# A change to a kernel

A Trainium2 kernel in raw Bass. Each change is traced through the code before it is run; then its result is given, and at the end why.

## The inputs

From the reference program:

~~~python
D_MODEL = 1024
BATCH = 1
SEQ = 256
DEPTH = 1
PLE_DIM = 256
EPS = 1e-6
GDN_HEADS = 8
GDN_DK = 128
GDN_DV = 128
GDN_CONV = 4
GDN_CHUNK = 64
GDN_QK = GDN_HEADS * GDN_DK
GDN_V = GDN_HEADS * GDN_DV
FOX_HEADS = 16
FOX_HD = 64
FOX_W = FOX_HEADS * FOX_HD
FOX_QBLOCK = 128
N_EXPERTS = 64
TOP_K = 8
D_EXPERT = 256
D_SHARED = 256
ROUTED_SCALE = 2.5
MOE_TOKEN_BLOCK = 128
IN_SPLITS = (2 * GDN_QK + GDN_V, GDN_V, GDN_HEADS, GDN_HEADS, 3 * FOX_W, FOX_HEADS, 2 * D_MODEL)
D_IN = 2 * GDN_QK + 2 * GDN_V + 2 * GDN_HEADS + 3 * FOX_W + FOX_HEADS + 2 * D_MODEL
kernel_name = 'hybrid_gdn_fox_moe_block'
_drawn_inputs = setup_inputs
def setup_inputs(seed: int = 0) -> dict:
    key = jax.random.key(seed)
    ks = jax.random.split(key, 32)
    f32 = jnp.float32
    L = DEPTH
    def nrm(k, shape, fan_in):
        return jax.random.normal(k, shape, f32) * (fan_in ** -0.5)
    def gain(k, shape):
        return 1.0 + 0.05 * jax.random.normal(k, shape, f32)
    dt = jnp.exp(jax.random.uniform(ks[5], (L, GDN_HEADS), f32, math.log(1e-3), math.log(0.1)))
    return {
        'x': jax.random.normal(ks[0], (BATCH, SEQ, D_MODEL), f32),
        'p': jax.random.normal(ks[1], (DEPTH, BATCH, SEQ, PLE_DIM), f32),
        'norm_mix': gain(ks[2], (L, D_MODEL)),
        'w_in': nrm(ks[3], (L, D_MODEL, D_IN), D_MODEL),
        'conv_w': nrm(ks[4], (L, GDN_CONV, 2 * GDN_QK + GDN_V), GDN_CONV),
        'a_log': jnp.log(jax.random.uniform(ks[6], (L, GDN_HEADS), f32, 1.0, 16.0)),
        'dt_bias': dt + jnp.log(-jnp.expm1(-dt)),
        'gdn_norm': gain(ks[7], (L, GDN_DV)),
        'fox_f_bias': 3.0 + 0.5 * jax.random.normal(ks[8], (L, FOX_HEADS), f32),
        'q_norm': gain(ks[9], (L, FOX_HD)),
        'k_norm': gain(ks[10], (L, FOX_HD)),
        'w_branch_gdn': nrm(ks[11], (L, GDN_V, D_MODEL), GDN_V),
        'w_branch_fox': nrm(ks[12], (L, FOX_W, D_MODEL), FOX_W),
        'w_out': nrm(ks[13], (L, D_MODEL, D_MODEL), D_MODEL),
        'norm_ffn': gain(ks[14], (L, D_MODEL)),
        'w_router': nrm(ks[15], (L, D_MODEL, N_EXPERTS), D_MODEL),
        'router_bias': 0.01 * jax.random.normal(ks[16], (L, N_EXPERTS), f32),
        'we_gate': nrm(ks[17], (L, N_EXPERTS, D_MODEL, D_EXPERT), D_MODEL),
        'we_up': nrm(ks[18], (L, N_EXPERTS, D_MODEL, D_EXPERT), D_MODEL),
        'we_down': nrm(ks[19], (L, N_EXPERTS, D_EXPERT, D_MODEL), D_EXPERT),
        'ws_gate': nrm(ks[20], (L, D_MODEL, D_SHARED), D_MODEL),
        'ws_up': nrm(ks[21], (L, D_MODEL, D_SHARED), D_MODEL),
        'ws_down': nrm(ks[22], (L, D_SHARED, D_MODEL), D_SHARED),
        'w_ple': nrm(ks[23], (L, PLE_DIM, D_MODEL), PLE_DIM),
        'ple_norm': gain(ks[24], (L, D_MODEL)),
        'ple_gate_norm': gain(ks[25], (L, D_MODEL)),
        'w_ple_gate': nrm(ks[26], (L, D_MODEL, D_MODEL), D_MODEL),
    }
def setup_inputs(seed=0):
    import zlib
    import numpy as np
    out = dict(_drawn_inputs(seed))
    spreads = {}
    factors = {'ple_norm': 3.012, 'ple_gate_norm': 7.603}
    for name, (base, spread) in spreads.items():
        noise = np.random.default_rng([zlib.crc32(name.encode()), seed]).standard_normal(out[name].shape)
        drawn = base * np.exp(spread * noise) if base else spread * noise
        out[name] = jnp.asarray(drawn.astype(out[name].dtype))
    for name, factor in factors.items():
        out[name] = (out[name] * factor).astype(out[name].dtype)
    return out
~~~

## The kernel

This version passes the check below. Parts that the changes do not touch are left out, as marked.

~~~python
from contextlib import ExitStack
import concourse.bass as bass
from concourse import mybir
P = 128
F32 = mybir.dt.float32
BF16 = mybir.dt.bfloat16
ALU = mybir.AluOpType
ACT = mybir.ActivationFunctionType
AX = mybir.AxisListType
S, D = 256, 1024
NT = S // P
KC = D // P
GH, DK = 8, 128
FH, FD = 16, 64
NE, TOPK, DE = 64, 8, 256
ROUTED_SCALE = 2.5
EPS = 1e-6
BLK = 32
# ... lines 19 to 21 left out
WT = 512
A_SLOTS = 3
CAP = 32
PAIRS = NE // 2
EW = KC * DE
PAIR_WORDS = 6 * EW
LOOKAHEAD = 4
SLOTS = 3
TURNS = tuple(len(range(i, PAIRS, SLOTS)) for i in range(SLOTS))
# ... lines 31 to 46 left out
LO, HI = slice(0, HC), slice(HC, KC)
# ... lines 48 to 102 left out
def program(nc, x, p, norm_mix, w_in, conv_w, a_log, dt_bias, gdn_norm, fox_f_bias, q_norm, k_norm,
# ... lines 104 to 106 left out
    with ctx:
# ... lines 108 to 111 left out
        bank = [ctx.enter_context(nc.psum_tensor(f"bank{i}", [P, 512], F32)) for i in range(8)]
# ... lines 113 to 123 left out
        rbias = sb("rbias", [P, NE])
        NX = NE + LOOKAHEAD
        posx = sb("posx", [P, NT, NX])
        gparts = sb("gparts", [P, NT, NX, 3], BF16)
        iota = sb("iota", [P, CAP])
        onehot = sb("onehot", [P, NT * 2 * CAP], BF16)
# ... lines 130 to 135 left out
        passes = sb("passes", [P, 3], mybir.dt.int32)
        gslot = sb("gslot", [P, 1])
        wsm = sb("wsm", [P, KC, 32])
        wrt = sb("wrt", [P, KC, NE])
        stat_used = [0]
        stat = sb("stat", [P, 1000])
        def stats(n):
            lo = stat_used[0]
            stat_used[0] += n
            assert stat_used[0] <= 1000
            return stat[:, lo:lo + n]
        A_WORDS = 45056
        arena = sb("arena", [P, A_WORDS])
        def at(lo, n):
            assert lo + n <= A_WORDS
            return arena[:, lo:lo + n]
# ... lines 152 to 156 left out
        def prob(lo, n=16):
            return at(lo, n * P).rearrange("p (b t) -> p b t", b=n)
# ... lines 159 to 191 left out
        ering = [at(lo, PAIR_WORDS) for lo in pair_at]
        gu_in = [r[:, 0:4 * EW].rearrange("p (m e w) -> p m e w", m=2, e=2) for r in ering]
        d_in = [r[:, 4 * EW:6 * EW].rearrange("p (e w) -> p e w", e=2) for r in ering]
        D0, D1, D2 = (lo + 4 * EW for lo in pair_at)
# ... lines 196 to 204 left out
        hid, sil = at(B0 + 7168, 256), at(B0 + 7424, 256)
        hidT = at(B0 + 7680, 256).rearrange("p (c t) -> p c t", c=2)
        spare = actT[:, :, :].rearrange("p c t -> p (c t)")
        spread = [spare[:, P // 2 * i:P // 2 * (i + 1)].bitcast(BF16) for i in range(SLOTS)]
        spread_last = spare[:, 256:256 + P]
# ... lines 210 to 221 left out
        GBLOCKS = ((0, 0, 0, WT), (0, 1, WT, D), (1, 1, WT, D), (1, 0, 0, S), (1, 0, S, WT))
# ... lines 223 to 228 left out
        def quarters(lo):
            return [at(lo + HC * P * i, HC * P).rearrange("p (c t) -> p c t", c=HC) for i in range(4)]
        left = [actT, oT, ofT, mixT]
        tok = [quarters(lo) for lo in (R1 + 4096, RZ, R1, 0)]
        wdif = [at(lo, HC * WT).rearrange("p (c n) -> p c n", c=HC) for lo in (R1, R1, TV, TPB, R1 + 2048, 2048)]
        holes = (RF + 1536, RF + 3840)
        m1 = [at(lo, WT) for lo in (R1 + 2048, R1 + 3072, holes[0], holes[0], R2 + 4096, TDT)]
        m5 = [at(lo, WT) for lo in (R1 + 2560, R1 + 3584, holes[1], holes[1], R2 + 4608, TDT + WT)]
# ... lines 237 to 275 left out
        gu_loaded = [sem(f"gu_loaded{i}") for i in range(SLOTS)]
        d_loaded = [sem(f"d_loaded{i}") for i in range(SLOTS)]
# ... lines 278 to 281 left out
        onehot_ready = sem("onehot_ready")
        xa_filled, xb_filled = sem("xa_filled"), sem("xb_filled")
        xa_ready, xb_ready = sem("xa_ready"), sem("xb_ready")
        place_filled, place_ready = sem("place_filled"), sem("place_ready")
        pgu_filled, psilu, phid_ready = sem("pgu_filled"), sem("psilu"), sem("phid_ready")
        phidT_filled, phidT_ready = sem("phidT_filled"), sem("phidT_ready")
        y_filled = [sem("y0_filled"), sem("y1_filled")]
        y_ready = [sem("y0_ready"), sem("y1_ready")]
        y_high, y_rest, y_mid, y_split = (sem(q) for q in ("y_high", "y_rest", "y_mid", "y_split"))
        last_spread = sem("last_spread")
        spread_made, place_half, iota_moved, gate_mask = (sem(q) for q in ("spread_made", "place_half", "iota_moved", "gate_mask"))
        added = sem("added")
# ... lines 294 to 328 left out
        def result(p, n, j):
            dst, lo = ((zs, 0), (merge, 0), (merge, D), (mix, 0), (mixf, 0))[p]
            return dst[:, n, lo + WT * j:lo + WT * j + WT]
# ... lines 332 to 355 left out
        fold32, fold64 = sb("fold32", [P, 32]), sb("fold64", [P, NE])
# ... lines 357 to 363 left out
        sg = smallw[:, 0:NT * NE].rearrange("p (n e) -> p n e", n=NT)
        sel = smallw[:, NT * NE:2 * NT * NE].rearrange("p (n e) -> p n e", n=NT)
        gates = gbT[:, 0:NT * NE].rearrange("p (n e) -> p n e", n=NT)
        chosen = gbT[:, NT * NE:2 * NT * NE].rearrange("p (n e) -> p n e", n=NT)
# ... lines 368 to 371 left out
        def _(sp):
# ... lines 373 to 408 left out
            sp.dma_start(rbias[:, :], router_bias.to_broadcast([P, NE])).then_inc(router_loaded, 16)
# ... lines 410 to 442 left out
            def load_pair(s, pick, done):
                sp.wait_ge(pgu_filled, done)
                load_gate_up(s, pick)
                sp.wait_ge(y_filled[1], done)
# ... lines 447 to 449 left out
            load_gate_up(0, slice(0, 2))
# ... lines 451 to 456 left out
            load_gate_up(1, slice(2, 4))
            wait_filled(sp, "wo.D")
            load_gate_up(2, slice(4, 6))
# ... lines 460 to 463 left out
            load_down(2, slice(4, 6))
            sp.wait_ge(sgw_read, 1)
            load_down(1, slice(2, 4))
# ... lines 467 to 471 left out
            load_down(0, slice(0, 2))
            with sp.Fori(0, PAIRS // SLOTS - 1) as k:
                for s in range(SLOTS):
                    load_pair(s, bass.ds(k * 6 + (6 + 2 * s), 2), k * SLOTS + (s + 1))
            for i in range(PAIRS // SLOTS * SLOTS, PAIRS):
                load_pair(i % SLOTS, slice(2 * i, 2 * i + 2), i - SLOTS + 1)
            sp.wait_ge(passes_ready, 1)
            np_sp = sp.value_load(passes[0:1, 0:1], min_val=1, max_val=P // CAP)
            with sp.If(np_sp > 1):
                with sp.Fori(1, np_sp) as r:
                    with sp.Fori(0, PAIRS // SLOTS) as k:
                        for s in range(SLOTS):
                            load_pair(s, bass.ds(k * 6 + 2 * s, 2), r * PAIRS + k * SLOTS + (s - 1))
                    for i in range(PAIRS // SLOTS * SLOTS, PAIRS):
                        load_pair(i % SLOTS, slice(2 * i, 2 * i + 2), r * PAIRS + (i - 1))
            sp.wait_ge(pgu_filled, sp.value_load(passes[0:1, 2:3], min_val=PAIRS - 2, max_val=PAIRS * (P // CAP) - 2))
            for j in range(2):
                sp.dma_start(wpg[j], w_ple_gate[0].rearrange("(c q) n -> q c n", q=P)[:, :, WT * j:WT * j + WT]).then_inc(wpg_loaded, 16)
            for i, (n, _, lo, hi) in enumerate(GBLOCKS):
                sp.wait_ge(out_ready, i + 1)
                sp.dma_start(out[0, n * P:(n + 1) * P, lo:hi], gt[:, n, lo:hi]).then_inc(out_stored, 16)
            sp.wait_ge(out_stored, 16 * len(GBLOCKS))
        @block.gpsimd
        def _(pool):
# ... lines 496 to 511 left out
            g.iota(iota[:, :], [[1, CAP]], base=0, channel_multiplier=0, allow_small_or_imprecise_dtypes=True).then_inc(consts, 1)
            og = own_gate[:, :].rearrange("p (b k) -> p b k", b=4)
            seq(select(og, ones[:, 0:12].rearrange("p (b k) -> p b k", b=4), ALU.is_ge, 0.0, 0, [[-CAP, 4], [0, 3]], 1))
            select(og, og, ALU.is_ge, 0.0, CAP - 1, [[CAP, 4], [0, 3]], -1).then_inc(gate_mask, 1)
# ... lines 516 to 566 left out
        def _(act):
# ... lines 568 to 573 left out
            def squares(k, src, junk, ready=None):
                for n in range(NT):
                    if ready is None:
# ... lines 577 to 580 left out
            def drain(name, dst, func=ACT.Copy, cols_used=512, **kw):
# ... lines 582 to 589 left out
            for c in range(4):
                ins = a.activation(actT[:, 4 + c, P:S], ps("xT.1.1")[:, c * P:c * P + P], ACT.Copy, scale=dve_cols[:, c:c + 1])
# ... lines 592 to 598 left out
            def turned(i):
                j, n = TQ_ORDER[i]
                nm = f"tq.{n}.{j}"
                if n == 1 or j > 1:
                    wait_filled(act, nm)
                    a.activation(qk[:, n, WT * j:WT * j + WT], ps(nm)[:, :], ACT.Copy).then_inc(tq_copied, 1)
# ... lines 605 to 607 left out
            for c in range(12):
# ... lines 609 to 612 left out
                a.activation(v, v, ACT.Silu).then_inc(conv_done, 1)
# ... lines 614 to 623 left out
            def halves(name, dst, lo, scale):
                wait_filled(act, name)
                for q in (0, 2 * BLK):
                    rows_ = slice(q + lo, q + lo + BLK)
                    ins = a.activation(dst(rows_, q), ps(name)[rows_, :].rearrange("p (b t) -> p b t", b=2 * GH), ACT.Copy, scale=scale)
                ins.then_inc(drained[place[name][0]], 1)
            def keep(p, i):
                act.wait_ge(half_filled, 3 * p + i + 1)
                a.activation((m1, m5)[i][p], ps(f"{PAIRED[p]}.{'AC'[i]}")[:, :], ACT.Copy).then_inc(kept, 1)
# ... lines 633 to 647 left out
            for j in range(2):
                hi = slice(2 * BLK, P)
                wait_filled(act, f"P6.{j}")
                a.activation(p6[hi, GH * j:GH * j + GH, :], ps(f"P6.{j}")[hi, :].rearrange("p (b t) -> p b t", b=GH), ACT.Copy).then_inc(drained[place[f"P6.{j}"][0]], 1)
            activate(Z_, ACT.Silu, 0, 0)
            for j in range(2):
                lo = slice(0, 2 * BLK)
                wait_filled(act, f"V6.{j}")
                a.activation(vi[lo, GH * j:GH * j + GH, 2 * BLK:P], ps(f"V6.{j}")[lo, :].rearrange("p (b t) -> p b t", b=GH), ACT.Copy, scale=-1.0).then_inc(drained[place[f"V6.{j}"][0]], 1)
            activate(Z_, ACT.Silu, 0, 1)
            for j in range(2):
                hs = slice(4 * j, 4 * j + 4)
# ... lines 660 to 662 left out
            for n, j in BLOCKS[2:]:
                activate(Z_, ACT.Silu, n, j)
# ... lines 665 to 728 left out
            keep(WO_, 1)
            squares(1, h, hn, (2, 4))
            def normed_columns(n):
                for j in range(2):
                    drain(f"hT.{n}.{j}", actT[:, 4 * j:4 * j + 4, n * P:n * P + P])
            def first_part(n):
                act.wait_ge(xn_ready, NT + 2 * n + 2)
                a.activation(hparts[:, 0, n, :], hn[:, n, :], ACT.Copy).then_inc(first_parts, 1)
            normed_columns(0)
            embedding(0, 1)
            first_part(0)
            embedding(1, 0)
            normed_columns(1)
            embedding(1, 1)
            first_part(1)
            drain("routerT", routerT, cols_used=S)
            drain("router", sg[:, :, :], ACT.Sigmoid, cols_used=P)
            def place_rows(n):
                for j in range(2):
                    act.wait_ge(rows_opened, 2 * n + j + 1)
                    a.activation(bank[2 * n + j][:, :], h[:, n, WT * j:WT * j + WT], ACT.Copy).then_inc(h_placed, 1)
            place_rows(0)
            def shared_silu(n):
                wait_filled(act, f"sh.{n}")
                a.activation(ssil[n], ps(f"sh.{n}")[:, 0:DE], ACT.Silu).then_inc(gu_silu, 1)
            def shared_columns(n):
                act.wait_ge(hidT_filled, n + 1)
                a.activation(shidT[n], bank[6 + n][:, 0:DE].rearrange("p (c t) -> p c t", c=2), ACT.Copy).then_inc(hidT_ready, 1)
            def gathered(t):
                act.wait_ge(xa_filled, t)
                a.activation(xg[:, 0:4, :], bank[5][:, :].rearrange("p (c s) -> p c s", c=4), ACT.Copy).then_inc(xa_ready, 1)
            shared_silu(0)
            place_rows(1)
            shared_columns(0)
            shared_silu(1)
# ... lines 764 to 782 stand in the diff
                act.wait_ge(hsum_right, n + 1)
                a.activation(hn[:, n, :], hsum[:, n, :], ACT.Square, accum_out=ss_x[2][:, n:n + 1]).then_inc(sumsq, 1)
            for i, (dst, b) in enumerate(((g1, 4), (g5, 6))):
                act.wait_ge(pg_filled, (1, 3)[i])
                a.activation(dst, bank[b][:, :], ACT.Copy).then_inc(gkept, 1)
            act.wait_ge(rinv_made, 3 * NT)
            for i, (n, _, lo, hi) in enumerate(GBLOCKS):
                act.wait_ge(gjoined, (1, 3, 5, 6, 7)[i])
                a.activation(gt[:, n, lo:hi], gt[:, n, lo:hi], ACT.Sigmoid, scale=rinv_x[2][:, n:n + 1]).then_inc(sg_ready, 1)
        @block.tensor
        def _(pe):
            t = nc.tensor
            def open_bank(name):
                b, turn = place[name]
                if turn > 0:
                    pe.wait_ge(drained[b], turn)
                return bank[b]
            def close(ins, name):
                ins.then_inc(filled[place[name][0]], 1)
            def transposes(name, srcs, rows_in=P):
                o = open_bank(name)
                for i, v in enumerate(srcs):
                    w = v.shape[1]
                    ins = t.transpose(o[0:w, i * P:i * P + rows_in], v, ident[0:rows_in, 0:rows_in])
                close(ins, name)
            def part_transposes(name, srcs):
                o = open_bank(name)[0:48, 0:P].bitcast(BF16)
                for i, v in enumerate(srcs):
                    ins = t.transpose(o[:, i * P:i * P + P], v.rearrange("p k b -> p (k b)"), identb[:, :])
                close(ins, name)
            def project(name, w, n, lhs=actT):
                o = open_bank(name)
                for c in range(KC):
                    ins = t.matmul(o[:, :], lhs[:, c, n * P:n * P + P], w[:, c, :], start=(c == 0), stop=(c == KC - 1))
                close(ins, name)
# ... lines 818 to 906 left out
            for c2 in range(12):
# ... lines 908 to 934 left out
                if c2 == 2:
# ... lines 936 to 938 left out
                    for k, m in enumerate((tri, ones)):
                        for n in range(NT):
                            lo = 48 * k + 24 * n
                            ins = t.matmul(o[:, lo:lo + 24], m[:, :], la[:, n, :], start=True, stop=True)
# ... lines 943 to 1053 left out
            def products(g):
                o = [open_bank(f"s.{2 * g + i}") for i in range(2)]
                for i in range(2):
                    hp = slice(FD * i, FD * i + FD)
                    t.matmul(o[i][:, 0:P], foxT[hp, g, 0:P], foxT[hp, 8 + g, 0:P], start=True, stop=True)
                for i in range(2):
                    hp = slice(FD * i, FD * i + FD)
# ... lines 1061 to 1074 left out
            for g in range(8):
# ... lines 1076 to 1092 left out
                for k, (lo, n) in enumerate(((0, 0), (P, 0), (P, 1))):
                    for i in range(2):
                        c = 2 * D + FD * (2 * g + i)
                        ins = t.matmul(o[FD * i:FD * i + FD, lo:lo + P], fox[:, n, c:c + FD], probsT[i][:, k * P:k * P + P],
# ... lines 1097 to 1142 left out
            for c in range(HC):
                for q in range(2):
                    ins = t.matmul(o[NE * q:NE * q + NE, 0:S], wrt[:, HC * q + c, :], actT[:, HC * q + c, :], start=(c == 0), stop=(c == HC - 1))
            close(ins, "routerT")
            pe.wait_ge(sgw_loaded, 16)
            def shared(n, w, lo, chunks=range(KC)):
                o = ps(f"sh.{n}")
                for c in chunks:
                    ins = t.matmul(o[:, lo:lo + DE], actT[:, c, n * P:n * P + P], w[:, c, :], start=(c == 0), stop=(c == KC - 1))
# ... lines 1152 to 1157 left out
            def shared_columns(n):
# ... lines 1159 to 1161 left out
            def shared_down(n):
                pe.wait_ge(hidT_ready, n + 1)
                for j in range(2):
                    for c in range(2):
                        ins = t.matmul(bank[2 * n + j][:, :], shidT[n][:, c, :], sdw[:, c, WT * j:WT * j + WT],
                                       start=False, stop=False, skip_group_check=True)
# ... lines 1168 to 1172 left out
            for n in range(NT):
                ins = t.matmul(o[:, NE * n:NE * n + NE], routerT[:, n * P:n * P + P], fold64[:, :], start=True, stop=True)
# ... lines 1175 to 1179 left out
            pe.wait_ge(onehot_ready, 1)
            o = open_bank("rank")
            t.matmul(o[:, 0:2 * NE], stri[:, :], chosen[:, :, :], start=True, stop=True)
            close(t.matmul(o[:, 2 * NE:4 * NE], ones[:, :], chosen[:, :, :], start=True, stop=True), "rank")
            shared(1, sgw, 0, range(4, KC)).then_inc(sgw_read, 1)
            pe.wait_ge(suw_loaded, 16)
            close(shared(0, suw, DE), "sh.0")
            shared(1, suw, DE, range(0, 4))
# ... lines 1188 to 1191 left out
            shared_columns(0)
            close(shared(1, suw, DE, range(4, KC)), "sh.1")
            def gather(t_):
                pe.wait_ge(onehot_ready, t_ + 1)
                for half, s in ((0, xa_filled), (1, xb_filled)):
                    for c in range(4):
                        for n in range(NT):
                            for k in range(3):
                                ins = t.matmul(bank[5 + half][:, c * P + n * 2 * CAP:c * P + (n + 1) * 2 * CAP], hparts[:, k, n, (4 * half + c) * P:(4 * half + c + 1) * P],
                                               onehot[:, n * 2 * CAP:(n + 1) * 2 * CAP], start=(k == 0), stop=(k == 2))
                    ins.then_inc(s, 1)
            def places(e2):
                t.transpose(bank[7][:, DE:DE + CAP * 2].bitcast(BF16), onehot[:, :], identb[:, :])
                t.matmul(bank[7][:, 400:412], onehot[:, :], gparts[:, :, e2, :], start=True, stop=True).then_inc(place_filled, 1)
            def add_parts(s):
                for j in range(2):
                    for k in range(3):
                        for n in range(NT):
                            hp = slice(2 * CAP * n, 2 * CAP * n + 2 * CAP)
                            ins = t.matmul(bank[2 * n + j][:, :], spread[s][hp, :], yparts[hp, k, WT * j:WT * j + WT],
                                           start=False, stop=False, skip_group_check=True)
                ins.then_inc(added, 1)
            def add_whole():
                for j in range(2):
                    for n in range(NT):
                        hp = slice(2 * CAP * n, 2 * CAP * n + 2 * CAP)
                        ins = t.matmul(bank[2 * n + j][:, :], spread_last[hp, :], y[hp, WT * j:WT * j + WT],
                                       start=False, stop=False, skip_group_check=True)
                ins.then_inc(added, 1)
            pe.wait_ge(parts_ready, NT)
            wait_drained(pe, "rank")
            pe.wait_ge(hidT_ready, 1)
            gather(1)
            pe.wait_ge(gparts_ready, 1)
            places(slice(0, 2))
            pe.wait_ge(passes_ready, 1)
            np_pe = pe.value_load(passes[0:1, 0:1], min_val=1, max_val=P // CAP)
            def pair(s, prev, before, turn, e2, splits, columns=None):
                pe.wait_ge(gu_loaded[s], turn * 32)
                pe.wait_ge(xa_ready, before + 1)
                pe.wait_ge(xb_ready, before + 1)
                pe.wait_ge(y_ready[0], before + 1)
                for c in range(KC):
                    for i in range(2 * NT):
                        w = gu_in[s][:, :, i % 2, c * DE:c * DE + DE]
                        ins = t.matmul(bank[4][i * CAP:i * CAP + CAP, :], xg[:, c, i * CAP:i * CAP + CAP], w, start=(c == 0), stop=(c == KC - 1))
                ins.then_inc(pgu_filled, 1)
                pe.wait_ge(y_ready[1], before + 1)
                pe.wait_ge(place_ready, before + 1)
                if columns is not None:
                    columns(1)
                if prev is None:
                    pe.wait_ge(last_spread, splits + 1)
                    add_whole()
                else:
                    pe.wait_ge(y_split, splits)
                    add_parts(prev)
                pe.wait_ge(phid_ready, before + 1)
                if columns is not None:
                    pe.wait_ge(hidT_ready, 2)
# ... lines 1252 to 1288 stand in the diff
            pe.wait_ge(y_ready[1], last + 1)
            pe.wait_ge(place_ready, last + 1)
            pe.wait_ge(last_spread, np_pe + 1)
            for n in range(NT):
                hp = slice(2 * CAP * n, 2 * CAP * n + 2 * CAP)
                for j in range(2):
                    t.matmul(bank[2 * n + j][:, :], spread_last[hp, :], y[hp, WT * j:WT * j + WT],
                             start=False, stop=True, skip_group_check=True).then_inc(added, 1)
            for n in range(NT):
                pe.wait_ge(hsum_left, n + 1)
                pe.wait_ge(hsum_right, n + 1)
                for j in range(2):
                    for c in range(4):
                        ins = t.transpose(bank[2 * n + j][:, c * P:c * P + P], hsum[:, n, (4 * j + c) * P:(4 * j + c + 1) * P], ident[:, :])
                    ins.then_inc(hidT_filled, 1)
            pe.wait_ge(wpg_loaded, 32)
            def gate_product(o, lhs, rhs, fresh=True):
                for c in range(GC):
                    ins = t.matmul(o, lhs[:, c, :], rhs[:, c, :], start=fresh and c == 0, stop=c == GC - 1, skip_group_check=not fresh)
                ins.then_inc(pg_filled, 1)
            pe.wait_ge(hT_ready, 1)
            gate_product(bank[4][:, :], actT[:, 0:GC, 0:P], gb00)
            pe.wait_ge(hT_ready, 2)
            gate_product(bank[5][:, :], actT[:, GC:KC, 0:P], gb10)
            pe.wait_ge(gtok_made, 1)
            pe.wait_ge(gdif_made, 1)
            gate_product(bank[6][:, :], gtok[0], gdif)
            pe.wait_ge(gtok_made, 3)
            pe.wait_ge(gdif_made, 2)
            gate_product(bank[7][:, :], gtok[2], gb00)
            pe.wait_ge(gtok_made, 4)
            pe.wait_ge(gkept, 2)
            gate_product(bank[6][:, :], gtok[3], gb11, False)
            pe.wait_ge(gdif_made, 3)
            pe.wait_ge(gjoined, 2)
            gate_product(bank[7][:, :], gtok[1], gb01, False)
            pe.wait_ge(gdif_made, 4)
            pe.wait_ge(hT_ready, 2 * NT)
            for half in range(2):
                gate_product(bank[half][:, 0:S], actT[:, GC:KC, P:S], gdif[:, :, half * S:half * S + S])
        @block.vector
        def _(dve):
# ... lines 1331 to 1367 left out
            for fold, k in ((fold32, 32), (fold64, NE)):
# ... lines 1369 to 1623 left out
            def gated(n, j, lo=0):
                return merge[:, n, lo + WT * j:lo + WT * j + WT]
# ... lines 1626 to 1741 left out
            dve.wait_ge(kept, 2 * WO_ + 2)
            dve.wait_ge(dve_step, k[1])
            k11 = step(onto(1, 1, m5[WO_]))
            dve.wait_ge(half_filled, 3 * WO_ + 3)
            dve.wait_ge(dve_step, k[0])
            onto(0, 1, ps("wo.B")[:, :]).then_inc(u_made, 1)
            wait_filled(dve, "wo.C")
            dve.wait_ge(u_made, WO_ + 1)
            close(onto(0, 1, ps("wo.C")[:, :]), "wo.C")
            ready(1, "wo.C")
            def normed(n):
                dve.wait_ge(rinv_made, NT + n + 1)
                for j in range(2):
                    cs_ = slice(HC * j, HC * j + HC)
                    v.scalar_tensor_tensor(out=hn[:, n, WT * j:WT * j + WT].rearrange("p (c q) -> p c q", c=HC),
                                           in0=h[:, n, :].rearrange("p (q c) -> p c q", c=KC)[:, cs_, :], scalar=rinv_x[1][:, n:n + 1],
                                           in1=ngain.rearrange("p (q c) -> p c q", c=KC)[:, cs_, :], op0=ALU.mult, op1=ALU.mult).then_inc(xn_ready, 1)
            wait_filled(dve, "wo.B")
            dve.wait_ge(dve_step, k11)
            k10 = step(onto(1, 0, ps("wo.B")[:, :]))
            close(onto(1, 1, ps("wo.B")[:, :]), "wo.B")
            ready(2, "wo.B")
            dve.wait_ge(ngain_loaded, 16)
            normed(0)
            dve.wait_ge(dve_step, k10)
            wait_filled(dve, "wo.D")
            close(onto(1, 0, ps("wo.D")[:, :]), "wo.D")
            ready(3, "wo.D")
            normed(1)
            embedding(0, 1)
            embedding(1, 0)
            def rest_of_parts(n):
                dve.wait_ge(first_parts, n + 1)
                dve.wait_ge(xn_ready, 3 * NT)
                for j in range(2):
# ... lines 1777 to 1782 stand in the diff
            wait_drained(dve, "e.1.1")
            for j in range(2):
                v.memset(y[:, WT * j:WT * j + WT], 0.0).then_inc(y_ready[j], 1)
            wait_drained(dve, "router")
            for n in range(NT):
                seq(v.tensor_tensor(sel[:, n, :], sg[:, n, :], rbias[:, :], ALU.add))
                seq(v.max(top[:, n, :], sel[:, n, :]))
                seq(v.match_replace(out=gates[:, n, :], in_to_replace=top[:, n, :], in_values=sel[:, n, :], imm_value=-1e30))
                ins = v.tensor_tensor(chosen[:, n, :], gates[:, n, :], sel[:, n, :], ALU.not_equal)
                if n == 1:
                    ins.then_inc(onehot_ready, 1)
                else:
                    seq(ins)
            dve.wait_ge(onehot_ready, 1)
            for n in range(NT):
                seq(v.tensor_tensor(gates[:, n, :], chosen[:, n, :], sg[:, n, :], ALU.mult))
                seq(v.tensor_reduce(gsum[:, n, 0:1], gates[:, n, :], AX.X, ALU.add))
                seq(v.reciprocal(gsum[:, n, 1:2], gsum[:, n, 0:1]))
                seq(v.tensor_scalar(gates[:, n, :], gates[:, n, :], gsum[:, n, 1:2], ROUTED_SCALE, ALU.mult, ALU.mult))
            def shared_hidden(n):
                dve.wait_ge(gu_silu, n + 1)
                up = ps(f"sh.{n}")[:, DE:2 * DE].rearrange("p (q c) -> p c q", c=2)
                close(v.tensor_tensor(shid[n].rearrange("p (c q) -> p c q", c=2), ssil[n].rearrange("p (q c) -> p c q", c=2), up, ALU.mult), f"sh.{n}")
            wait_filled(dve, "rank")
            px = posx[:, :, 0:NE]
            seq(v.tensor_scalar(px, ps("rank")[:, 0:2 * NE].rearrange("p (n c) -> p n c", n=NT), 1.0, None, ALU.add))
            seq(v.tensor_tensor(px, px, chosen[:, :, :], ALU.mult))
            seq(v.tensor_scalar(px, px, -1.0, None, ALU.add))
            seq(v.tensor_scalar(posx[:, :, NE:NX], posx[:, :, 0:LOOKAHEAD], -float(CAP), None, ALU.add))
            close(v.tensor_reduce(gsum[:, 0, 0:1], ps("rank")[:, 2 * NE:4 * NE], AX.X, ALU.max), "rank")
            wait_drained(dve, "rank")
            m, q = gsum[:, 0, 0:1], gsum[:, 0, 1:2]
            seq(v.tensor_scalar(q, m, float(CAP), 1.0, ALU.is_gt, ALU.add))
            for k in range(2, P // CAP):
                seq(v.scalar_tensor_tensor(out=q, in0=m, scalar=float(CAP * k), in1=q, op0=ALU.is_gt, op1=ALU.add))
            seq(v.tensor_copy(passes[:, 0:1], q))
            seq(v.tensor_scalar(passes[:, 1:2], q, float(PAIRS // 2), None, ALU.mult))
            v.tensor_scalar(passes[:, 2:3], q, float(PAIRS), -2.0, ALU.mult, ALU.add).then_inc(passes_ready, 1)
            r1 = sel[:, :, :]
            gp = lambda k: gparts[:, :, 0:NE, k]
            seq(v.tensor_copy(gp(0), gates[:, :, :]))
            seq(v.tensor_tensor(r1, gates[:, :, :], gp(0), ALU.subtract))
            seq(v.tensor_copy(gp(1), r1))
            seq(v.tensor_tensor(gp(2), r1, gp(1), ALU.subtract))
            v.tensor_copy(gparts[:, :, NE:NX, :], gparts[:, :, 0:LOOKAHEAD, :]).then_inc(gparts_ready, 1)
            dve.wait_ge(passes_ready, 1)
            def place_tokens(e2):
                dst = onehot[:, :].rearrange("p (n e s) -> p n e s", n=NT, e=2)
# ... lines 1831 to 1837 stand in the diff
                dve.wait_ge(xb_filled, t)
                v.tensor_copy(xg[:, 4:8, :], bank[6][:, :].rearrange("p (c s) -> p c s", c=4)).then_inc(xb_ready, 1)
                dve.wait_ge(place_filled, t)
                seq(v.tensor_copy(spread[s], bank[7][:, DE:DE + CAP * 2].bitcast(BF16)))
                seq(v.tensor_tensor(gpart[:, :], bank[7][:, 400:412], own_gate[:, :], ALU.mult))
                v.tensor_reduce(gslot[:, :], gpart[:, :], AX.X, ALU.add).then_inc(place_ready, 1)
            dve.wait_ge(gate_mask, 1)
# ... lines 1845 to 1856 stand in the diff
                dve.wait_ge(phid_ready, before + 1)
                v.tensor_tensor(gpart[:, :], bank[7][:, 400:412], own_gate[:, :], ALU.mult).then_inc(place_half, 1)
# ... lines 1859 to 1872 stand in the diff
                dve.wait_ge(y_high, splits + 1)
                v.tensor_tensor(y, y, yparts[:, 0, :], ALU.subtract).then_inc(y_rest, 1)
                dve.wait_ge(y_rest, splits + 1)
# ... lines 1876 to 1891 stand in the diff
            for n in range(NT):
                for j in range(2):
                    dve.wait_ge(hidT_filled, NT + 2 * n + j + 1)
                    src = bank[2 * n + j][:, :].rearrange("p (a b) -> p a b", a=4)
                    v.tensor_tensor(actT[:, 4 * j:4 * j + 4, n * P:n * P + P], src, bc(cols[:, R_NPG + 4 * j:R_NPG + 4 * j + 4], 2, P), ALU.mult).then_inc(hT_ready, 1)
            dve.wait_ge(hT_ready, 2 * NT)
            a00, a01 = actT[:, 0:GC, 0:P], actT[:, GC:KC, 0:P]
            a10, a11 = actT[:, 0:GC, P:S], actT[:, GC:KC, P:S]
            dve.wait_ge(added, np_dve * PAIRS + 4)
            v.tensor_tensor(gtok[0], a10, a11, ALU.add).then_inc(gtok_made, 1)
            dve.wait_ge(wpg_loaded, 32)
            v.tensor_tensor(gdif, gb01, gb00, ALU.subtract).then_inc(gdif_made, 1)
            v.tensor_tensor(gtok[1], a00, a10, ALU.subtract).then_inc(gtok_made, 1)
            dve.wait_ge(gtok_made, 1)
            v.tensor_tensor(gtok[2], gtok[0], a00, ALU.subtract).then_inc(gtok_made, 1)
            dve.wait_ge(gdif_made, 1)
            dve.wait_ge(pg_filled, 1)
            v.tensor_tensor(gb00, gb11, gdif, ALU.subtract).then_inc(gdif_made, 1)
            dve.wait_ge(gtok_made, 3)
            v.tensor_tensor(gtok[3], a01, gtok[2], ALU.subtract).then_inc(gtok_made, 1)
            dve.wait_ge(erinv, NT)
            def gated_out(i):
                n, _, lo, hi = GBLOCKS[i]
                dve.wait_ge(sg_ready, i + 1)
                o = gt[:, n, lo:hi]
                seq(v.scalar_tensor_tensor(out=o, in0=e_t[:, n, lo:hi], scalar=e_ri[:, n:n + 1], in1=o, op0=ALU.mult, op1=ALU.mult))
                v.tensor_tensor(o, o, hsum[:, n, lo:hi], ALU.add).then_inc(out_ready, 1)
            dve.wait_ge(gkept, 1)
            dve.wait_ge(pg_filled, 2)
            v.tensor_tensor(gt[:, 0, 0:WT], g1, bank[5][:, :], ALU.add).then_inc(gjoined, 1)
            v.tensor_tensor(gb01, gb11, gb01, ALU.subtract).then_inc(gdif_made, 1)
            dve.wait_ge(gdif_made, 3)
            dve.wait_ge(pg_filled, 3)
            v.tensor_tensor(gdif, gb10, gb00, ALU.subtract).then_inc(gdif_made, 1)
            dve.wait_ge(pg_filled, 4)
# ... lines 1927 to 1962 left out
~~~

## The check

Each version is built for the chip and then run in the instruction-level simulator with its race detector on. The run must end, and the outputs must be finite and agree with the reference within bounds. A version can fail by a data race, a semaphore race, a deadlock, NaN or inf, wrong values, a read of memory that it has not written, or a refusal by the build. The simulator fills memory that was never written with NaN and refuses most reads of bytes that still belong to an earlier tile.

## Change 1, to the kernel above

~~~diff
--- before.py
+++ after.py
@@ -764,19 +764,29 @@
             gathered(1)
             shared_columns(1)
             act.wait_ge(passes_ready, 1)
-            np_act = act.value_load(passes[0:1, 1:2], min_val=PAIRS // 2, max_val=PAIRS // 2 * (P // CAP))
-            with act.Fori(0, np_act) as k:
-                for s in range(2):
-                    t = k * 2 + (s + 1)
-                    act.wait_ge(pgu_filled, t)
-                    a.activation(sil, bank[4][:, 0:DE], ACT.Silu).then_inc(psilu, 1)
-                    act.wait_ge(phidT_filled, t)
-                    a.activation(hidT, bank[7][:, 0:DE].rearrange("p (c t) -> p c t", c=2), ACT.Copy).then_inc(phidT_ready, 1)
-                    gathered(k * 2 + (s + 2))
-                    act.wait_ge(y_filled[0], t)
-                    a.activation(y[:, 0:WT], bank[4][:, :], ACT.Copy).then_inc(y_ready[0], 1)
-            for n in range(NT):
-                act.wait_ge(added, np_act * 2 + (2 * n + 2))
+            np_act = act.value_load(passes[0:1, 0:1], min_val=1, max_val=P // CAP)
+            def hidden(t):
+                act.wait_ge(pgu_filled, t)
+                a.activation(sil, bank[4][:, 0:DE], ACT.Silu).then_inc(psilu, 1)
+                act.wait_ge(phidT_filled, t)
+                a.activation(hidT, bank[7][:, 0:DE].rearrange("p (c t) -> p c t", c=2), ACT.Copy).then_inc(phidT_ready, 1)
+            def output(t):
+                act.wait_ge(y_filled[0], t)
+                a.activation(y[:, 0:WT], bank[4][:, :], ACT.Copy).then_inc(y_ready[0], 1)
+            def experts(r):
+                with act.Fori(0, PAIRS - 1) as k:
+                    hidden(r * PAIRS + k + 1)
+                    gathered(r * PAIRS + k + 2)
+                    output(r * PAIRS + k + 1)
+                hidden(r * PAIRS + PAIRS)
+                output(r * PAIRS + PAIRS)
+            experts(0)
+            with act.If(np_act > 1):
+                with act.Fori(1, np_act) as r:
+                    gathered(r * PAIRS + 1)
+                    experts(r)
+            for n in range(NT):
+                act.wait_ge(added, np_act * PAIRS + (2 * n + 2))
                 a.activation(hsum[:, n, WT:D], bank[2 * n + 1][:, :], ACT.Copy).then_inc(hsum_right, 1)
             for n in range(NT):
                 act.wait_ge(hsum_left, n + 1)
@@ -1252,37 +1262,49 @@
                 for c in range(2):
                     ins = t.transpose(bank[7][:, c * P:c * P + P], hid[:, c * P:c * P + P], ident[:, :])
                 ins.then_inc(phidT_filled, 1)
-                gather(before + 2)
+                if e2 is not None:
+                    gather(before + 2)
                 pe.wait_ge(phidT_ready, before + 1)
-                places(e2)
+                if e2 is not None:
+                    places(e2)
                 pe.wait_ge(d_loaded[s], turn * 16)
                 for j in range(2):
-                    if j == 1:
+                    if j == 1 and e2 is not None:
                         pe.wait_ge(xa_ready, before + 2)
                     for c in range(2):
                         for i in range(2 * NT):
                             ins = t.matmul(bank[4 + j][i * CAP:i * CAP + CAP, :], hidT[:, c, i * CAP:i * CAP + CAP],
                                            d_in[s][:, i % 2, c * D + WT * j:c * D + WT * j + WT], start=(c == 0), stop=(c == 1))
                     ins.then_inc(y_filled[j], 1)
-            def all_but_last(r, columns=None):
-                pair(0, None, r * PAIRS, r * TURNS[0] + 1, slice(2, 4), r, columns)
-                with pe.Fori(0, PAIRS // SLOTS) as k:
+            def triples(r, lo, hi):
+                with pe.Fori(lo, hi) as k:
                     for i in range(1, SLOTS + 1):
                         s = i % SLOTS
                         pair(s, i - 1, r * PAIRS + k * SLOTS + i, r * TURNS[s] + k + (2 if s == 0 else 1), bass.ds(k * 6 + (2 * i + 2), 2),
                              r * (PAIRS - 1) + k * SLOTS + i)
+            def first_pair(r, columns=None):
+                pair(0, None, r * PAIRS, r * TURNS[0] + 1, slice(2, 4), r, columns)
             def last_pair(r):
-                pair(1, 0, r * PAIRS + (PAIRS - 1), r * TURNS[1] + TURNS[1], slice(NE, NE + 2), r * (PAIRS - 1) + (PAIRS - 1))
+                pair(1, 0, r * PAIRS + (PAIRS - 1), r * TURNS[1] + TURNS[1], None, r * (PAIRS - 1) + (PAIRS - 1))
             wait_drained(pe, "sh.1")
             pe.wait_ge(h_placed, 2 * NT)
-            all_but_last(0, shared_columns)
+            first_pair(0, shared_columns)
+            triples(0, 0, 2)
             pe.wait_ge(sdw_loaded, 16)
-            for n in range(NT):
-                shared_down(n)
+            shared_down(0)
+            triples(0, 2, 4)
+            shared_down(1)
+            triples(0, 4, PAIRS // SLOTS)
             last_pair(0)
             with pe.If(np_pe > 1):
                 with pe.Fori(1, np_pe) as r:
-                    all_but_last(r)
+                    pe.wait_ge(y_ready[1], r * PAIRS + 1)
+                    pe.wait_ge(phidT_ready, r * PAIRS)
+                    pe.wait_ge(place_ready, r * PAIRS)
+                    gather(r * PAIRS + 1)
+                    places(slice(0, 2))
+                    first_pair(r)
+                    triples(r, 0, PAIRS // SLOTS)
                     last_pair(r)
             last = np_pe * PAIRS
             pe.wait_ge(y_ready[0], last + 1)
@@ -1777,6 +1799,8 @@
                     wait_filled(dve, f"hT.{n}.{j}")
                 seq(v.tensor_tensor(hn[:, n, :], hn[:, n, :], hparts[:, 0, n, :], ALU.subtract))
                 seq(v.tensor_copy(hparts[:, 1, n, :], hn[:, n, :]))
+                if n == 1:
+                    shared_hidden(0)
                 v.tensor_tensor(hparts[:, 2, n, :], hn[:, n, :], hparts[:, 1, n, :], ALU.subtract).then_inc(parts_ready, 1)
             rest_of_parts(0)
             embedding(1, 1)
@@ -1831,7 +1855,6 @@
                 return v.tensor_tensor(dst, bc(bc(iota[:, :], 1, 2), 1, NT), bc(posx[:, :, e2], 3, CAP), ALU.is_equal).then_inc(onehot_ready, 1)
             place_tokens(slice(0, 2))
             rest_of_parts(1)
-            shared_hidden(0)
             shared_hidden(1)
             v.memset(spread_last, 0.0).then_inc(last_spread, 1)
             def gathered(t, s):
@@ -1845,12 +1868,13 @@
             gathered(1, 0)
             place_tokens(slice(2, 4))
             np_dve = dve.value_load(passes[0:1, 0:1], min_val=1, max_val=P // CAP)
-            def pair(following, before, e2, splits=None):
+            def hidden(before):
                 dve.wait_ge(psilu, before + 1)
                 dve.wait_ge(place_ready, before + 1)
                 up = bank[4][:, DE:2 * DE].rearrange("p (q c) -> p c q", c=2)
                 v.scalar_tensor_tensor(out=hid.rearrange("p (c q) -> p c q", c=2), in0=sil.rearrange("p (q c) -> p c q", c=2),
                                        scalar=gslot[:, 0:1], in1=up, op0=ALU.mult, op1=ALU.mult).then_inc(phid_ready, 1)
+            def take(following, before):
                 dve.wait_ge(xb_filled, before + 2)
                 v.tensor_copy(xg[:, 4:8, :], bank[6][:, :].rearrange("p (c s) -> p c s", c=4)).then_inc(xb_ready, 1)
                 dve.wait_ge(place_filled, before + 2)
@@ -1859,14 +1883,14 @@
                 v.tensor_copy(spread[following], bank[7][:, DE:DE + CAP * 2].bitcast(BF16)).then_inc(spread_made, 1)
                 dve.wait_ge(place_half, before + 1)
                 v.tensor_reduce(gslot[:, :], gpart[:, :], AX.X, ALU.add).then_inc(place_ready, 1)
-                place_tokens(e2)
-                if splits is None:
-                    dve.wait_ge(spread_made, before)
-                    v.tensor_copy(spread_last, spread[1]).then_inc(last_spread, 1)
+            def output(before):
                 dve.wait_ge(y_filled[1], before + 1)
                 v.tensor_copy(y[:, WT:D], bank[5][:, :]).then_inc(y_ready[1], 1)
-                if splits is None:
-                    return
+            def pair(following, before, e2, splits):
+                hidden(before)
+                take(following, before)
+                place_tokens(e2)
+                output(before)
                 dve.wait_ge(y_ready[0], before + 2)
                 dve.wait_ge(y_ready[1], before + 2)
                 v.tensor_copy(yparts[:, 0, :], y).then_inc(y_high, 1)
@@ -1876,16 +1900,26 @@
                 v.tensor_copy(yparts[:, 1, :], y).then_inc(y_mid, 1)
                 dve.wait_ge(y_mid, splits + 1)
                 v.tensor_tensor(yparts[:, 2, :], y, yparts[:, 1, :], ALU.subtract).then_inc(y_split, 1)
-            with dve.Fori(0, np_dve) as r:
+            def experts(r):
                 pair(1, r * PAIRS, slice(4, 6), r * (PAIRS - 1))
                 with dve.Fori(0, PAIRS // SLOTS) as k:
                     for i in range(1, SLOTS + 1):
                         pair((i + 1) % SLOTS, r * PAIRS + k * SLOTS + i, bass.ds(k * 6 + (2 * i + 4), 2),
                              r * (PAIRS - 1) + k * SLOTS + i)
-                pair(0, r * PAIRS + (PAIRS - 1), slice(NE + 2, NE + 4))
-                dve.wait_ge(onehot_ready, r * PAIRS + (PAIRS + 3))
-                v.tensor_scalar(iota[:, :], iota[:, :], float(CAP), None, ALU.add).then_inc(iota_moved, 1)
-                dve.wait_ge(iota_moved, r + 1)
+                last = r * PAIRS + (PAIRS - 1)
+                hidden(last)
+                dve.wait_ge(spread_made, last)
+                v.tensor_copy(spread_last, spread[1]).then_inc(last_spread, 1)
+                output(last)
+            experts(0)
+            with dve.If(np_dve > 1):
+                with dve.Fori(1, np_dve) as r:
+                    dve.wait_ge(onehot_ready, r * PAIRS + 2)
+                    v.tensor_scalar(iota[:, :], iota[:, :], float(CAP), None, ALU.add).then_inc(iota_moved, 1)
+                    dve.wait_ge(iota_moved, r)
+                    take(0, r * PAIRS - 1)
+                    place_tokens(slice(2, 4))
+                    experts(r)
             for n in range(NT):
                 dve.wait_ge(added, np_dve * PAIRS + (2 * n + 1))
                 v.tensor_copy(hsum[:, n, 0:WT], bank[2 * n][:, :]).then_inc(hsum_left, 1)
~~~

### Trace

1. Hunks in order.
- ACT: trip count now reads `passes[0:1, 0:1]`. The loop becomes 31 trips plus a tail, and later rounds sit under `act.If`. It touches banks 4, 5, 7, `sil`, `hidT`, `xg`, `y`, `added`.
- PE `pair`: `e2 is None` drops the look-ahead gather and places.
- PE driver: `triples` split 0-2, 2-4, 4-10, with `shared_down` between. Later rounds gather for themselves on banks 5, 6, 7.
- DVE: `shared_hidden(0)` moves before the third-part subtraction of token tile 1.
- DVE `pair` is cut into `hidden`, `take`, `output`. The last pair loses `take` and `place_tokens`, and later rounds get a head that moves `iota`.

2. ACT counts. PAIRS is 32.
- In round 0, `gathered(1)` runs before the loop. Trips k = 0, 15, 30 run hidden 1, 16, 31, gathered 2, 17, 32 and output 1, 16, 31; the tail runs hidden(32), output(32).
- PE fills xa once before the pairs and once in each of pairs 0..30, 32 in all, so no wait asks for a 33rd.
- The `added` wait was `(q*16)*2 + 2n+2` and is now `q*32 + 2n+2`, which is equal. `passes[:, 0:1]` is written before the increment of `passes_ready` that ACT waits for.

3. Is `onehot_ready` still aligned?
- `chosen` gives 1, `place_tokens(0:2)` 2, and `place_tokens(2:4)` 3. DVE pair b gives b+4 for b = 0..30, ending at 34.
- PE pair b calls `gather(b+2)`, which waits for b+3: pair 0 for 3, pair 15 for 18, pair 30 for 33.
- Pair 31 gathers nothing. The counts meet.

4. What does value 34 hold?
- DVE pair 30 has k=9, i=3, so the slice starts at 54+6+4 = 64. Those columns are `posx[0:2] - CAP`, within the width of 68.
- Compared with the unmoved `iota`, they select rows of experts 0 and 1 for the next round. PE then runs `gather(33)`, waiting for 34, and `places(slice(0, 2))` with those experts' gates, which are the right pair.
- DVE waits for `r*PAIRS+2` = 34, moves `iota`, waits `iota_moved >= 1`, takes, then places (2,4) for 35. PE pair 32 waits for 35.
- Round 2 starts at 35+31 = 66 = 2*32+2, and `iota` has moved r times in round r.

5. Does the new PE head overwrite PSUM still being read?
- Bank 5 holds the second half of pair 31's output. `y_ready[1]` counts 1 from memset plus 32 outputs, and `pe.wait_ge(y_ready[1], r*PAIRS + 1)` asks for 33.
- Bank 6 was drained by xb_ready 32, which pair 31 waited for at its start.
- Bank 7 columns 0:256 are released by phidT_ready 32. The place columns are released by place_ready 32 (1 initially plus takes 0..30).
- The `spread` copy carries another semaphore, `spread_made`, but it stands ahead of the reduction on the Vector queue, which the Trainium skill's TensorE page gives as strict FIFO. Also, y_ready[1] 33 comes from an operation behind an explicit wait for `spread_made` 31. No open read remains.

6. The last PE pair dropped its guard `pe.wait_ge(xa_ready, before + 2)` for bank 5. The last gather into bank 5 was filled in pair 30, and its ACT read is xa_ready 32, which pair 31 awaits as `before + 1`. Nothing new enters bank 5 in between. Bank 4 is freed by phid_ready 32, itself behind psilu. The Trainium skill's PSUM page makes a shared bank and quadrant the hazard, and both banks are ordered here.

7. DVE head `take(0, r*PAIRS - 1)`, r=1, before=31.
- It waits for xb_filled 33, place_filled 33 and phid_ready 32. All have producers: the PE head and `hidden(31)`.
- `xg[:, 4:8]` was last read by pair 31's products, which precede psilu 32. ACT's `gathered(33)` follows `hidden(32)`, which waited for pgu_filled 32.
- `spread[0]` was last read by `add_parts(0)` in PE pair 31, ahead of the awaited gather. `gslot` is rewritten after phid_ready 32, and `gpart` was consumed by the reduction behind place_ready 32.
- `place_ready` becomes 33, as PE pair 32 requires. The following `place_tokens` overwrites `onehot` only after gather 33 and places 33 completed.

8. `spread_made` and `last_spread`.
- Takes 0..30 give 31; the wait for `last` = 31 passes and `spread[1]` is pair 31's, since pair 30 passes (3+1)%3 = 1. In round 1 the head adds one and pairs 32..62 add 31, giving 63 = last.
- `last_spread` is 1 from memset and 2 after round 0. PE's first pair of round 1 asks for 2, and the final add asks for np+1. The old reader of `spread_last`, `add_whole`, lies 31 pairs earlier.

9. `y` and its parts.
- `y_split` ends round 0 at 31, and the last PE pair waits for 0*31+31. Pair 33 waits for 31+0+1 = 32, made after pair 32.
- `add_whole` in pair 32 reads pair 31's `y` behind y_ready[0] and y_ready[1] at 33. New writes to `y` need y_filled 33, issued after that addition.

10. Could the round boundary deadlock? PE head needs DVE `output(31)`, which needs y_filled[1] 32 from pair 31. ACT gathered(33) needs PE's gather. DVE take needs PE's gather and places. PE pair 32 needs both of them, and its y_ready[0] 33 comes from ACT output(32), issued before gathered(33). No cycle. The loader's thresholds on `pgu_filled` and `y_filled[1]` count one per pair, still true.

11. Split triples. Ranges 0-2, 2-4, 4-10 give before = 1..6, 7..12, 13..30 with unchanged formulas. At k=9, i=3, e2 is 62, the last real pair. The `shared_down` additions land in banks 0..3 with `start=False`, in TensorE order with the others, so only the fp32 order of addition differs. `hidT_ready` 2 was awaited in pair 0. The load behind `sdw_loaded` is not printed. The printed loader lines after `load_down(0)` contain none, so a load on that queue would precede the pairs; a load on another queue cannot be checked.

12. Moved `shared_hidden(0)`. It needs gu_silu 1, hence `sh.0` filled, which PE closes before its wait for `parts_ready` NT. PE's `shared_columns(0)` also stands before that wait. No printed cycle arises. The addresses of `shid[0]` against `hn[:, 1]`, and what the load of `suw` waits for, are left out; either could matter and neither is shown to. `seq` before it still closes the write of `hparts[:, 1]`. `spread_last`'s memset still follows `shared_hidden(1)`, so the shared products' reads of `actT` are over.

13. The tail. `added` is np*32 when the pairs end; the four closing increments meet DVE's 2n+1 and ACT's 2n+2 on different banks. The surplus `onehot` of the final round is never read. No new operand changes engine or memory kind, and the bases passed to `wait_ge` are integers or loop expressions of the existing forms.

14. Weighing. No printed line yields a fault. The riskiest new access is the round-head gather into bank 5, closed by `pe.wait_ge(y_ready[1], r * PAIRS + 1)`. The remaining doubt is the unprinted placement of `shid[0]`, `suw` and `sdw`. The forecast is that the version passes.

Verdict before the run: it passes the check (chance of passing: 84 in 100).

### Result

The version deadlocked.

~~~text
DeadlockException: Deadlock detected!
simulate(): machine quiescent with 11 timeline(s) still parked — deadlock:
  The program has branches, so an instruction said to be still to come may never run.
  Core 0: PE is stuck at I-4849 (RegisterAlu, just before kernel.py:1317): place_ready (Sem199) is 32 and must be >= 33. DVE I-6205 (TensorReduce, kernel.py:1885) would have added 1, but DVE has gone past it and it hasn't run.
  Core 0: ACT is stuck at I-976 (Activation, kernel.py:790): added (Sem218) is 32 and must be >= 34. PE I-4851 (Matmult, kernel.py:1317) would add 1, but comes 1 instruction after I-4849, where PE is stuck; 3 more instructions would add to it.
  Core 0: PL is stuck at I-482 (TensorScalarPtr, kernel.py:520): sumsq (Sem137) is 4 and must be >= 5. ACT I-983 (Activation, kernel.py:794) would add 1, but comes 4 instructions after I-976, where ACT is stuck; 1 more instruction would add to it.
  Core 0: DVE is stuck at I-6370 (TensorCopy, kernel.py:1925): added (Sem218) is 32 and must be
~~~

## Trying a fix

PE waits for `place_ready` at 33 and finds 32. The target is `last + 1` with `last = np_pe * PAIRS`, so one round ran. The old last pair also reduced into `gslot`, giving 1 + 32. The change leaves `take` out of the last DVE pair: `gathered(1, 0)` gives 1 and takes 0 to 30 give 31, hence 32. A later round adds its head take and 31 more, so the total is `np * PAIRS`, never one above. The `TensorReduce` named stands in a `take` that DVE passed without running, likely in the skipped branch. ACT's `added` wait (32, needing 34) and PL's `sumsq` wait follow; the DVE entry is cut off. The closing wait must ask for `last`. Restoring the last take would bring back the dropped look-ahead. The closing `y_ready` and `last_spread` targets still match their counts.

~~~diff
--- before.py
+++ after.py
@@ -1310,5 +1310,5 @@
             pe.wait_ge(y_ready[0], last + 1)
             pe.wait_ge(y_ready[1], last + 1)
-            pe.wait_ge(place_ready, last + 1)
+            pe.wait_ge(place_ready, last)
             pe.wait_ge(last_spread, np_pe + 1)
             for n in range(NT):
~~~

The target becomes 32 after one round and 32 more per further round, exactly what DVE produces. The closing additions then run and release ACT, DVE and PL. Bank 7 stays ordered: the last place reads precede `place_ready` 32, and the `spread` copy is behind `last_spread`. What remains is a hidden fault in the tail, which had not run, or a race around the moved `shared_hidden(0)`. Neither shows in the printed lines. Chance of passing: 88 in 100.

The patched version passed the check.

The run confirms that the closing count was the fault; the patched version was not run on a chip. The patch cures it and gives up nothing of the change. As the last pair already waits for `before + 1`, which equals `last`, the lowered wait holds back nothing further. Only one round ran, so the counts for later rounds, the round-head gather and `take` rest on the code. No other place to mend shows.

## Why change 1 failed

The rule, from the code, is that a `wait_ge` needs increments that add up to the value it names, on the path that runs. Before the change, the last pair's own look-ahead made the closing increment, so the `+ 1` was right for any number of rounds. A chip would hang too; the Trainium skill's page on hangs names unsatisfiable semaphore waits as a cause.

The trace in hindsight. No step counted the retained wait `pe.wait_ge(place_ready, last + 1)` after the pairs. Step 13, on the tail, checked only `added`. Step 5 already had the total: "place_ready 32 (1 initially plus takes 0..30)". Setting that beside `last + 1` for one round would have shown the hang before the run.

Step 10 looked for deadlock only at the round boundary. Step 7 did reach `place_ready` 33, but through `take(0, r*PAIRS - 1)` under `dve.If(np_dve > 1)`, which adds nothing after the final round.

Step 6 said of bank 5 that "Nothing new enters bank 5 in between", which is false: after the gather, pair 30 writes the second half of its own output there. The conclusion still holds, because pair 31 waits for `y_ready[1]` 32, the Vector engine's read of that output, as well as for `xa_ready` 32. Step 14's "No printed line yields a fault" is false, since both the wait and all its increments are printed.

Step 5 supported the order of the `spread` copy with strict FIFO; issue order alone is not completion, but PE awaits `place_ready` 32, whose increment stands on the reduction behind the copy. The explicit wait for `spread_made` 31 before `output(last)`, which step 5 also named, covers it a second time.

To carry over. When a change removes a producer from some path or iteration, recount the total of each semaphore it incremented and compare it with every wait that is left, inside the loop and after it, for one round and for several.
